# A change to a kernel

A Trainium2 kernel in raw Bass. Each change is traced through the code before it is run; then its result is given, and at the end why.

## The inputs

From the reference program:

~~~python
D_MODEL = 2048
BATCH = 1
SEQ = 256
DEPTH = 1
HEAD_DIM = 64
ATTN_HEADS = D_MODEL // 128
KV_HEADS = ATTN_HEADS // 4
Q_DIM = ATTN_HEADS * HEAD_DIM
KV_DIM = KV_HEADS * HEAD_DIM
WINDOW = 128
ATTN_BLOCK = 128
ROPE_THETA = 10000.0
D_INNER = D_MODEL
SSM_HEAD_DIM = 64
SSM_HEADS = D_INNER // SSM_HEAD_DIM
SSM_GROUPS = 4
D_STATE = 128
CONV_WIDTH = 4
CHUNK = 128
CONV_DIM = D_INNER + 2 * SSM_GROUPS * D_STATE
FFN_HIDDEN = -(-(8 * D_MODEL) // (3 * 256)) * 256
PLE_DIM = 256
IN_DIM = Q_DIM + 2 * KV_DIM + D_INNER + CONV_DIM + SSM_HEADS + 2 * D_MODEL
NORM_EPS = 1e-6
SSM_NORM_EPS = 1e-5
ATTN_WIDTH = D_MODEL // 2
N_Q_HEADS = ATTN_WIDTH // HEAD_DIM
N_KV_HEADS = N_Q_HEADS // 4
GQA_GROUP = N_Q_HEADS // N_KV_HEADS
N_BRANCH = 3
CMP_LEN = 32
CMP_STRIDE = 16
CMP_OVERLAP = CMP_LEN // CMP_STRIDE
SLC_LEN = 64
SLC_TOPK = 16
WINDOW_2 = 512
Q_BLOCK = 64
CONV_CHANNELS = D_MODEL - ATTN_WIDTH
CONV_TAPS = 31
D_MIX = ATTN_WIDTH + CONV_CHANNELS
FFN_CONV_TAPS = 3
def setup_inputs(seed=0):
    out = dict(first_inputs(seed))
    for name, value in second_inputs(seed + 1).items():
        if name != "x":
            out[name + "_2"] = value
    return out
def setup_inputs(seed=0):
    import zlib
    import numpy as np
    out = dict(_drawn_inputs(seed))
    spreads = {}
    factors = {'conv_b': 3.386,
     'd_skip': 3.203,
     'sinks': 7.612,
     'g_ple': 6.527,
     'mix_norm_g_2': 5.321,
     'cmp_pos_2': 2.846,
     'conv_b_2': 20.484,
     'conv_ln_g_2': 18.064,
     'conv_ln_b_2': 37.871,
     'ffn_norm_g_2': 3.89,
     'ffn_conv_b_2': 22.066,
     'final_norm_g_2': 22.075}
    for name, (base, spread) in spreads.items():
        noise = np.random.default_rng([zlib.crc32(name.encode()), seed]).standard_normal(out[name].shape)
        drawn = base * np.exp(spread * noise) if base else spread * noise
        out[name] = __import__('jax').numpy.asarray(drawn.astype(out[name].dtype))
    for name, factor in factors.items():
        out[name] = (out[name] * factor).astype(out[name].dtype)
    return out
~~~

## The kernel

This version passes the check below. Parts that the changes do not touch are left out, as marked.

~~~python
from collections import deque
import numpy as np
import concourse.bass as bass
from concourse import mybir
F32 = mybir.dt.float32
F32R = mybir.dt.float32r
I32 = mybir.dt.int32
ALU = mybir.AluOpType
ACT = mybir.ActivationFunctionType
AXX = mybir.AxisListType.X
ADD, SUB, MUL, MAX, MIN = ALU.add, ALU.subtract, ALU.mult, ALU.max, ALU.min
P = 128
T = 256
# ... lines 14 to 16 left out
NEG = -1e30
NSUB = 4
NRAW = 4
NHL = 5
LEAD = 4
# ... lines 22 to 28 stand in the diff
VOFF = {}
_o = 0
for _n, _w in VECS:
# ... lines 32 to 37 stand in the diff
        self.n = len(names) or 1
        self.place = {s: j + 1 for j, s in enumerate(names)}
    def at(self, i, s=None):
        return i * self.n + (self.place[s] if s is not None else self.n)
class Lane:
    def __init__(self, plan):
        self.plan, self.todo, self.live, self.width = plan, deque(), [], 1
# ... lines 45 to 55 left out
        for stage in list(self.live):
# ... lines 57 to 69 left out
def stage(name, i, n, late=0, gaps=()):
    out = [None] * late
    for ph in range(n):
        out.append(ph)
        if ph in gaps:
            out.append(None)
    return (name, i, out)
class Unit:
    def __init__(self, w, row0, nk, c0, rhs, ev, i, nc=256, more=0, nat=False, gens=(), gens2=(), before=(), mid=(),
                 banks=(0, 1, 2), pace=1, hold=0, k0=0, mode="one"):
        self.w, self.row0, self.nk, self.c0, self.rhs, self.ev, self.i = w, row0, nk, c0, rhs, ev, i
        self.nc, self.nat, self.gens, self.gens2 = nc, nat, list(gens), list(gens2)
        self.mode, self.more = mode, more
        self.before, self.mid, self.banks, self.pace, self.hold, self.k0 = before, mid, banks, pace, hold, k0
def attn1_stage(t, late):
    return stage("attn1", t, 4, late, (1, 2))
def attn2_stage(t, late):
    return stage("attn2", t, 9, late)
def all_units():
    us = []
    add = lambda *p, **k: us.append(Unit(*p, **k))
    order = lambda i: "turn" if i else "joint"
# ... lines 92 to 98 stand in the diff
    for i in range(12):
        add("w_in", 0, 16, 3584 + 256 * i, "U1", "ev_xbc", i, mode="full" if i < FULL_XBC else "turn",
            gens2=[stage("conv4", i, 3)] + ([stage("dt", 0, 2)] if i == 0 else []))
    for i in range(8):
        add("w_in", 0, 16, 6688 + 256 * i, "U1", "ev_ga", i, mode="turn", before=("all",) if i == 0 else (),
            gens=[stage("ssd", g, 6) for g in range(4)] if i == 0 else (), pace=2)
# ... lines 105 to 128 left out
    for i in range(8):
        add("w_ple_gate", 0, 16, 256 * i, "P1H", "ev_pg", i, mode=order(i), mid=(("norm", 3, 0),) if i == 0 else (),
            hold=HOLD if i == 0 else 0, banks=wide)
    def ca_cg(i, mode="full", mid=(), **k):
        add("w_in_2", 0, 16, 2608 + 256 * i, "U2", "ev_ca", i, mode=mode, mid=mid[:1] if i else mid, **k)
        add("w_in_2", 0, 16, 3632 + 256 * i, "U2", "ev_cg", i, mode=mode, banks=k.get("banks", (0, 1, 2)),
            mid=(("load_w1", 0, 0),) if i == 0 else (), gens=[stage("full_u2", 0, 4)] if i == 0 else [],
# ... lines 136 to 142 stand in the diff
    ca_cg(0, "one", (("load_pos", 0, 0), ("join", 0, 0)), hold=HOLD)
    add("w_in_2", 0, 16, 1024, "U2", "ev_cmp", 0, mode="full", mid=(("load_w1", 1, 0),),
        gens=[stage("compress", 0, 3, 1)])
    add("w_in_2", 0, 16, 1280, "U2", "ev_cmp", 1, mode="full", mid=(("load_bias", 0, 0),),
        gens=[stage("compress", 1, 3, 1)])
# ... lines 148 to 153 left out
    q2(0, before=("side", 2))
# ... lines 155 to 179 left out
        u.bank, u.turn = b, (0, 1)
# ... lines 181 to 195 left out
    at, size = [], {}
# ... lines 197 to 201 left out
def make_plan(us):
    plan = []
    subs = pieces(us)
    side, conv = Lane(plan), Lane(plan)
    for s in range(NRAW):
        plan.append(("fetch", s, 0))
    nf, ns = NRAW, 0
# ... lines 209 to 225 left out
    held, later = [], []
# ... lines 227 to 268 left out
def hybrid_block_kernel(nc, a, out):
    units = all_units()
    plan, subs = make_plan(units)
    w_at, _ = weight_places(units, subs)
    BASE = 16512
    top = [BASE]
    def place(name, shape, dt=F32, at=None):
        n = 4
        for s in shape[1:]:
            n *= s
        if at is None:
            at = top[0]
            top[0] += (n + 31) // 32 * 32
        return nc.alloc_sbuf_tensor_at(name, shape, dt, offset=at)
# ... lines 283 to 289 left out
    at_big = top[0]
    BIGt = place("BIGt", [P, 22, 512], F32R)
    H = place("H", [P, 16, T])
# ... lines 293 to 299 stand in the diff
    SQA = place("SQA", [P, 2, T])
    Z = [place("Z0", [P, 2, 286]), place("Z1", [P, 2, 286])]
# ... lines 302 to 309 left out
    CBI = place("CBI", [P, 30, 16])
# ... lines 311 to 319 left out
    sc = at_big + 16384
# ... lines 321 to 326 left out
    RO = place("RO", [P, 2, 2, T], at=sc + 18432)
    PI = place("PI", [P, T], I32, at=sc + 22528)
    XD = place("XD", [P, 2, 512], at=sc + 8192)
    XDS = place("XDS", [P, 512], at=sc + 12288)
    STG = place("STG", [P, 512], at=sc + 14336)
    BNC = place("BNC", [P, 3, P], at=sc + 16384)
# ... lines 333 to 341 stand in the diff
    bg = at_big + 32768
    VN2 = place("VN2", [P, 2, 2, T], at=bg)
# ... lines 344 to 356 left out
    ZC = Z + [Z2, Z3]
    PPT = place("PPT", [P, 2, T], at=at_ch)
# ... lines 359 to 370 stand in the diff
    def two(ap):
        return ap.unsqueeze(1).broadcast_to([ap.shape[0], 2, ap.shape[1]])
# ... lines 373 to 376 left out
    def bank(b):
        return PS[:, b, :].rearrange("p (m t) -> p m t", m=2)
# ... lines 379 to 414 left out
    def steps(name, *names):
        return Steps(nc, name, *names)
# ... lines 417 to 426 stand in the diff
    pad, blank = steps("pad"), steps("blank")
# ... lines 428 to 441 left out
    sq_a, sq_d = steps("squared"), steps("squares_added")
# ... lines 443 to 449 stand in the diff
    evq_d, evk_d, evv_a = steps("ev_q"), steps("ev_k"), steps("ev_v", "c0", "c1")
    a1_pe = [steps(f"attn1_pe{u}", "sc", "tr", "o") for u in range(2)]
    a1_d = [steps(f"attn1_d{u}", "mask", "m0", "m1", "nm", "es", "den", "rc") for u in range(2)]
# ... lines 453 to 470 left out
    pg_d, pg_a, sqb_a, sqb_d = steps("ple_d", "a", "c", "h"), steps("ple_a"), steps("final_squares", "m0", "m1"), steps(
# ... lines 472 to 478 stand in the diff
        "compress_a")
# ... lines 480 to 514 left out
    for kind, i, ph in plan:
# ... lines 516 to 524 left out
    def sync_program(e):
        for i in (0, 2):
            src = a["xT"][512 * i:512 * (i + 1), :].rearrange("(t p) n -> p t n", p=P)
            e.dma_start(H[:, 4 * i:4 * i + 4, :], src).then_inc(x_in[i], 16)
        for kind, s, _ in plan:
            if kind == "load_w1":
# ... lines 531 to 539 stand in the diff
            src = a[units[subs[s][0]].w][w_at[s]:w_at[s] + P * w].rearrange("(p f) -> p f", p=P)
            if s >= NRAW:
                if s - NRAW in split_no:
                    e.wait_ge(split_lo.sem, split_no[s - NRAW] + 1)
                else:
                    e.wait_ge(sub_done.sem, s - NRAW + 1)
            e.dma_start(RAW[s % NRAW][:, 0:w], src).then_inc(raw_in[s % NRAW], 16)
# ... lines 547 to 549 left out
        e.wait_ge(stored, 8 * 16)
# ... lines 551 to 564 stand in the diff
        def load_pos(i, ph):
            e.wait_ge(sub_done.sem, end_of("ev_h", 23))
            for b in BLK:
                e.memset(b[:, :, :], 0.0).then_inc(blank.sem)
            e.dma_start(PSC[0:64, :, :], a["cmp_posT"]).then_inc(pos_k_in, 16)
            e.dma_start(PSC[64:128, :, :], a["cmp_posT"]).then_inc(pos_v_in, 16)
        def join(i, ph):
# ... lines 572 to 583 stand in the diff
    def tensor_program(e):
        def mm(o, l, r, start=True, stop=True):
            return e.matmul(o, l, r, start=start, stop=stop, skip_group_check=True)
# ... lines 587 to 589 left out
        def emptied(n):
            u = units[n]
            if u.mode in ("joint", "turn") and u.join is not None:
                e.wait_ge(joined.sem, joined.at(u.join))
# ... lines 594 to 611 left out
        def sub(s, _):
# ... lines 613 to 620 left out
            if u.mode == "full":
# ... lines 622 to 630 left out
                tok.then_inc(sub_done.sem)
# ... lines 632 to 637 left out
            for t in range(c):
# ... lines 639 to 674 left out
                if fin:
                    tok.then_inc(sub_done.sem)
        def norm(j, _):
            o = PS[:, 7, :]
            if j == 0:
                e.wait_ge(mats_in, 32)
# ... lines 681 to 687 left out
            mm(o[:, 0:T], mat("ones"), SQA[:, 0, :], True, False)
            mm(o[:, 0:T], mat("ones"), SQA[:, 1, :], False, True)
            for c in range(2):
# ... lines 691 to 712 stand in the diff
        def rope_k(t, ph):
            if ph:
# ... lines 715 to 721 stand in the diff
            for b, n in ((5, "dup"), (6, "rdup")):
                for hp in range(2):
                    tok = mm(PS[:, b, hp * T:(hp + 1) * T], mat(f"{n}{hp}"), KT1[:, t, :])
            tok.then_inc(rk_pe.sem)
        def attn1(t, ph):
# ... lines 727 to 761 left out
        def cums(i, ph):
# ... lines 763 to 769 left out
            mm(o[:, 64:96], mat("ones"), AN[:, 0, :]).then_inc(cum_pe.sem)
        def ssd(g, ph):
# ... lines 772 to 825 left out
        def join(i, _):
# ... lines 827 to 830 left out
            mm(o[:, 0:T], mat("ones"), SQB[:, 0, :], True, False)
            mm(o[:, 0:T], mat("ones"), SQB[:, 1, :], False, True)
            for c in range(2):
# ... lines 834 to 849 stand in the diff
                    e.wait_ge(cmp_d.sem, cmp_d.at(kv, "b11"))
# ... lines 851 to 853 left out
                    else:
                        e.wait_ge(cp_d.sem, cp_d.at(0, "gt"))
# ... lines 856 to 859 left out
            elif kv == 0:
                e.wait_ge(cp_d.sem, cp_d.at(0, "half"))
                e.wait_ge(w2_in, 16)
# ... lines 863 to 866 left out
            else:
                e.wait_ge(cp_d.sem, cp_d.at(1, "half"))
                e.wait_ge(cp_d.sem, cp_d.at(0, "c1"))
# ... lines 870 to 875 left out
        def dup_k2(br, ph):
            if ph:
                return
            e.wait_ge(k2_d.sem, k2_d.at(br))
            if br == 0:
                e.wait_ge(cp_d.sem, cp_d.at(1, "c1"))
# ... lines 882 to 893 left out
        def ln(_, ph):
            o = PS[:, 7, 0:T]
            if ph == 0:
                e.wait_ge(scc_d.sem, 8)
                after_odd(0)
                mm(o, mat("ones"), SCC).then_inc(ln_pe.sem)
            elif ph == 1:
                e.wait_ge(ln_d.sem, ln_d.at(0, "q7"))
                after_odd(1)
                mm(o, mat("ones"), SCC).then_inc(ln_pe.sem)
        def attn2(t, ph):
# ... lines 905 to 929 left out
            if ph == 0:
# ... lines 931 to 934 left out
                elif u:
# ... lines 936 to 942 stand in the diff
                for hh in range(2):
# ... lines 944 to 976 left out
                turn()
# ... lines 978 to 985 stand in the diff
        norm(6, 0)
    def scalar_program(e):
        def af(o, x, f, **k):
            return e.activation(o, x, f, **k)
        e.dma_start(CV[:, :], a["vecs"]).then_inc(cv_in, 16)
# ... lines 991 to 1002 stand in the diff
            if j >= NHL:
                e.wait_ge(sub_done.sem, split_list[j - NHL] + 1)
            af(WH[j % NHL][:, 0:w], RAW[s % NRAW][:, 0:w], ACT.Copy).then_inc(split_hi.sem)
        def far_half(u, o):
            e.wait_ge(sub_done.sem, u.end)
# ... lines 1008 to 1019 left out
        def full_u1(_, ph):
            for k in range(4 * ph, 4 * ph + 4):
                e.wait_ge(A["U1"].lo_made.sem, k + 1)
                e.wait_ge(sq_d.sem, k // 2 + 1)
                af(H[:, k, :], H[:, k, :], ACT.Copy, scale=vec("g_mix", k)).then_inc(full_a["U1"].sem)
        def full_u2(_, ph):
# ... lines 1026 to 1029 left out
            for k in range(4 * ph, 4 * ph + 4):
                e.wait_ge(A["U2"].lo_made.sem, k + 1)
                af(H[:, k, :], H[:, k, :], ACT.Copy, scale=G12[:, k:k + 1]).then_inc(full_a["U2"].sem)
        def ev_q2(n, u):
            if u.i == 3:
                e.wait_ge(h_kept, 8 * 16)
                e.wait_ge(sub_done.sem, u.end)
# ... lines 1037 to 1042 left out
        def seed(i, _):
            x = A["U1"]
            if i == 0:
                e.wait_ge(cv_in, 16)
            e.wait_ge(x_in[i], 16)
            for k in range(4 * i, 4 * i + 4):
                af(x.hi(k), H[:, k, :], ACT.Copy, scale=vec("g_mix", k)).then_inc(x.hi_made.sem)
        def square(j, t, src, buf):
            af(buf[:, :, :], src, ACT.Square).then_inc(sq_a.sem)
# ... lines 1052 to 1055 left out
        def norm(j, _):
            root(j)
        def sum_x(_, ph):
# ... lines 1059 to 1062 left out
        def rotary(_, ph):
            if ph == 2:
                e.wait_ge(rot_d.sem, 9)
                af(SIN[:, :], RO[:, 1, 0, :], ACT.Sin).then_inc(rot_a.sem)
                e.wait_ge(rot_d.sem, ROT["trig_in"])
                af(COS[:, :], RO[:, 0, 1, :], ACT.Sin).then_inc(rot_a.sem)
                e.wait_ge(row_in, 16)
                af(alog, alog, ACT.Exp).then_inc(rot_a.sem)
        def ev_v(n, u):
            e.wait_ge(nrm_d.sem, nrm_d.at(0, "rn"))
            e.wait_ge(sub_done.sem, u.end)
            for c in range(2):
                af(VN[:, c, :], tokens(u, c, 0, T), ACT.Copy, scale=rn(0, c)).then_inc(evv_a.sem)
        def attn1(t, ph):
# ... lines 1077 to 1087 left out
            elif ph == 1:
                e.wait_ge(d.sem, d.at(i, "rc"))
                for hh in range(2):
                    for b, c0, c1 in HALVES:
                        x = SX[:, hh, c0:c1]
                        af(x, x, ACT.Copy, scale=RC[:, hh, b:b + 1]).then_inc(ac.sem)
            elif ph == 2:
                S0 = (3, 6)[u]
                e.wait_ge(pe.sem, pe.at(i, "tr"))
                if i:
                    e.wait_ge(pe.sem, pe.at(i - 1, "o"))
# ... lines 1099 to 1106 stand in the diff
            if ph:
                return
            e.wait_ge(dt_d.sem, dt_d.at(0, "s3"))
            af(NAT[:, 5], NAT[:, 4], ACT.Exp, scale=-1.0).then_inc(dt_a.sem)
        def cums(_, ph):
# ... lines 1112 to 1114 left out
        def conv4(i, ph):
# ... lines 1116 to 1120 left out
            elif ph == 2:
                e.wait_ge(c4_d.sem, c4_d.at(i, "tc"))
                dst = XS[:, 2 * i:2 * i + 2, :] if i < 8 else BCT[:, 2 * (i - 8):2 * (i - 8) + 2, :]
                af(dst, TC[:, :, :], ACT.Copy, scale=0.5).then_inc(c4_a.sem)
        def ssd(g, ph):
# ... lines 1126 to 1136 left out
            if ph == 0:
# ... lines 1138 to 1142 left out
                af(BNC[:, :, :].rearrange("p a b -> p (a b)"), PS[:, 5, 0:384], ACT.Copy).then_inc(ssd_a.sem)
            elif ph == 1:
                e.wait_ge(ssd_pe.sem, ssd_pe.at(g, "st"))
                af(STG[:, :], PS[:, 5, :], ACT.Copy).then_inc(ssd_a.sem)
# ... lines 1147 to 1210 left out
        def ev_h(n, u):
# ... lines 1212 to 1219 left out
            elif i < 24:
                if i == 16:
                    e.wait_ge(sub_done.sem, end_of("ev_h", 7))
# ... lines 1223 to 1241 left out
        def hidden(i, x, first, second):
            e.wait_ge(*first)
            if i == 0:
                e.wait_ge(sub_done.sem, second[0])
            elif i == 11:
                e.wait_ge(sub_done.sem, second[1])
            for k in (2 * i, 2 * i + 1):
                af(x.hi(k % 22), TC[:, k - 2 * i, :], ACT.Copy, scale=0.5).then_inc(x.hi_made.sem)
# ... lines 1250 to 1258 left out
        def load_p(_, __):
            x = A["PH"]
            e.wait_ge(p_in, 16)
            for k in range(2):
                af(x.hi(k), PPT[:, k, :], ACT.Copy).then_inc(x.hi_made.sem)
        def ev_pp(n, u):
            i = u.i
            e.wait_ge(sub_done.sem, u.end)
            af(PR[:, 2 * i:2 * i + 2, :], bank(u.bank), ACT.Copy).then_inc(pp_a.sem)
        def ev_pg(n, u):
# ... lines 1269 to 1281 left out
            if i == 0:
                e.wait_ge(sub_done.sem, end_of("ev_h", 23))
            for k in (2 * i, 2 * i + 1):
                af(x.hi(k), H[:, k, :], ACT.Copy, scale=G12[:, k:k + 1]).then_inc(x.hi_made.sem)
        def join(_, __):
            root(4)
            ta = TA[:, :, :].rearrange("p a b -> p (a b)")[:, 0:T + 2]
            e.wait_ge(jn_d.sem, jn_d.at(0, "eps"))
# ... lines 1290 to 1300 stand in the diff
            af(TA[:, :, :], TA[:, :, :], ACT.Tanh, scale=0.5).then_inc(cg_a.sem)
        def compress(kv, ph):
            if ph == 1:
                e.wait_ge(cp_d.sem, cp_d.at(kv, "gt"))
                if kv:
                    e.wait_ge(cp_pe.sem, cp_pe.at(0, "w2"))
                af(GCM[:, :], GTM[:, :], ACT.Tanh, scale=0.5).then_inc(cp_a.sem)
        def ev_v2(n, u):
            br = u.i
            e.wait_ge(jn_d.sem, jn_d.at(0, "ru"))
            e.wait_ge(sub_done.sem, u.end)
            if br == 0:
                e.wait_ge(cp_pe.sem, cp_pe.at(1, "w1"))
            for c in range(2):
                af(VN2[:, br, c, :], tokens(u, c, 0, T), ACT.Copy, scale=RU[:, T + c:T + c + 1]).then_inc(v2_a.sem)
# ... lines 1316 to 1319 left out
        def attn2(t, ph):
# ... lines 1321 to 1324 left out
            def exps(br):
                e.wait_ge(d.sem, d.at(i, f"m1{br}"))
# ... lines 1327 to 1330 left out
            def scale(br):
                e.wait_ge(d.sem, d.at(i, f"rg{br}1"))
                for hh in range(2):
                    for b, c0, c1 in HALVES:
                        x = SX[:, hh, c0:c1]
                        af(x, x, ACT.Copy, scale=RC[:, hh, b:b + 1]).then_inc(ac.sem)
            def turned(br):
                e.wait_ge(pe.sem, pe.at(i, f"tr{br}"))
# ... lines 1339 to 1344 left out
                af(PT[:, :, :], PS[:, S0:S0 + 2, 0:384], ACT.Copy).then_inc(ac.sem)
# ... lines 1346 to 1355 left out
            elif ph == 5:
                e.wait_ge(pe.sem, pe.at(i, "trc"))
                e.wait_ge(pe.sem, pe.at(i, "o0"))
                af(PT[0:15, :, 0:256], PS[0:15, S0:S0 + 2, 0:256], ACT.Copy).then_inc(ac.sem)
# ... lines 1360 to 1362 left out
            elif ph == 8:
                x = A["MXA"]
                if t == 0:
                    e.wait_ge(cp_pe.sem, cp_pe.at(1, "w2"))
# ... lines 1367 to 1371 left out
        def ln(_, ph):
# ... lines 1373 to 1380 left out
            def swish(c):
# ... lines 1382 to 1386 left out
                if 0 < c < 9:
                    e.wait_ge(ln_d.sem, ln_d.at(0, f"z{c - 1}"))
                    af(x.hi(c - 1), TC[:, (c - 1) % 2, :], ACT.Copy, scale=0.5).then_inc(x.hi_made.sem)
# ... lines 1390 to 1444 left out
        ends_of_units = dict(ev_q=ev_q, ev_q2=ev_q2, ev_k=ev_k, ev_xbc=ev_xbc, ev_oa=ev_oa, ev_v=ev_v, ev_ga=ev_ga, ev_z=ev_z, ev_gs=ev_gs, ev_os=ev_os, ev_h=ev_h,
                             ev_g1=ev_g1, ev_u1=ev_u1, ev_pp=ev_pp, ev_pg=ev_pg, ev_cg=ev_cg, ev_v2=ev_v2,
                             ev_g2=ev_g2, ev_u2=ev_u2, ev_fin=ev_fin)
        def evac(n, _):
            u = units[n]
            if u.ev in ends_of_units:
# ... lines 1451 to 1457 stand in the diff
                todo[kind](i, ph)
        root(6)
    def vector_program(e):
# ... lines 1461 to 1468 left out
        def split(s, _):
# ... lines 1470 to 1472 left out
        def join_halves(u, o):
            e.wait_ge(far_out.sem, far_out.at(u.join))
# ... lines 1475 to 1477 left out
            e.wait_ge(joined.sem, joined.at(u.join))
# ... lines 1479 to 1482 left out
        def seed(i, _):
# ... lines 1484 to 1496 left out
        def norm(j, _, eps=1e-6):
# ... lines 1498 to 1502 left out
        def sum_x(_, ph):
            for t in (2 * ph, 2 * ph + 1):
                gather(0, t, (TB, TC)[t % 2])
        def rotary(_, ph):
            ang, kk, r0 = RO[:, 0, 0, :], RO[:, 0, 1, :], RO[:, 1, 0, :]
            big = 12582912.0
            c1, c2 = 6.25, 0.033203125
            c3 = float(np.float32(np.round((2 * np.pi - c1 - c2) * 2 ** 27) / 2 ** 27))
            c4 = float(np.float32(2 * np.pi - c1 - c2 - c3))
            if ph == 0:
                e.wait_ge(pos_in, 16)
                e.tensor_copy(ang, PI[:, :]).then_inc(rot_d.sem)
                e.wait_ge(rot_d.sem, 1)
                ts(ang, ang, vec("invf"), None, MUL).then_inc(rot_d.sem)
                e.wait_ge(rot_d.sem, 2)
                ts(kk, ang, float(np.float32(1 / (2 * np.pi))), big, MUL, ADD).then_inc(rot_d.sem)
                e.wait_ge(rot_d.sem, 3)
                ts(kk, kk, -big, None, ADD).then_inc(rot_d.sem)
            elif ph == 1:
                src = ang
                for n, c in enumerate((c1, c2, c3, c4)):
                    e.wait_ge(rot_d.sem, 4 + n)
                    stt(r0, kk, -c, src, MUL, ADD).then_inc(rot_d.sem)
                    src = r0
                lim = 3.1415925
                e.wait_ge(rot_d.sem, 8)
                ts(r0, r0, lim, -lim, MIN, MAX).then_inc(rot_d.sem)
            else:
                e.wait_ge(rot_d.sem, 9)
                ts(kk, r0, -1.0, None, MUL).then_inc(rot_d.sem)
                e.wait_ge(rot_d.sem, 10)
                tt(kk, kk, r0, MAX).then_inc(rot_d.sem)
                e.wait_ge(rot_d.sem, 11)
                ts(kk, kk, -1.0, float(np.float32(np.pi / 2)), MUL, ADD).then_inc(rot_d.sem)
# ... lines 1537 to 1548 stand in the diff
            o = QT[:, 2 * u.i:2 * u.i + 2, :]
            join_halves(u, o)
            stt(o, o, 0.125, two(rb(0)), MUL, MUL).then_inc(evq_d.sem)
        def rope_q(i, ph):
            o, x = QT[:, 2 * i:2 * i + 2, :], RO[:, 0, :, :]
            if ph:
# ... lines 1555 to 1561 stand in the diff
                tt(o, o, two(COS[:, :]), MUL).then_inc(rq_d.sem)
# ... lines 1563 to 1567 left out
        def rope_k(t, ph):
            if ph:
# ... lines 1570 to 1575 left out
                tt(x, bank(5), two(COS[:, :]), MUL).then_inc(rk_d.sem)
                tt(y, bank(6), two(SIN[:, :]), MUL).then_inc(rk_d.sem)
                e.wait_ge(rk_d.sem, rk_d.at(t, "y"))
                tt(KDU[:, 2 * t:2 * t + 2, :], x, y, ADD).then_inc(rk_d.sem)
        def attn1(t, ph):
# ... lines 1581 to 1584 left out
            if ph == 0:
                if t == 0:
                    e.wait_ge(mask_in, 16)
# ... lines 1588 to 1591 left out
                e.wait_ge(pe.sem, pe.at(i, "sc"))
                tt(SX[:, :, :], PS[:, S0:S0 + 2, 0:384], two(MK1[:, :]), ADD).then_inc(d.sem)
                e.wait_ge(d.sem, d.at(i, "mask"))
# ... lines 1595 to 1607 left out
        def ev_v(n, u):
            e.wait_ge(nrm_d.sem, nrm_d.at(0, "rn"))
            e.wait_ge(row_in, 16)
# ... lines 1611 to 1644 left out
        def cums(_, ph):
# ... lines 1646 to 1685 left out
        def ssd(g, ph):
# ... lines 1687 to 1695 left out
                tt(dk[:, :, :], bv, four(mat("negT")), ADD).then_inc(ssd_d.sem)
# ... lines 1697 to 1813 left out
        def load_p(_, __):
# ... lines 1815 to 1839 left out
        def join(_, __):
# ... lines 1841 to 1900 left out
        def compress(kv, ph):
# ... lines 1902 to 1914 left out
                e.wait_ge(cp_pe.sem, cp_pe.at(kv, "w2"))
# ... lines 1916 to 1930 left out
        def dup_k2(br, ph):
# ... lines 1932 to 1941 left out
            e.wait_ge(cp_pe.sem, cp_pe.at(1, "w2"))
# ... lines 1943 to 1973 left out
        def ln(_, ph):
# ... lines 1975 to 2027 left out
        def attn2(t, ph):
# ... lines 2029 to 2033 left out
            def scores(br):
                e.wait_ge(pe.sem, pe.at(i, f"sc{br}"))
                if br == 0:
                    if i:
                        e.wait_ge(pe.sem, pe.at(i - 1, "tr1"))
                    elif u:
# ... lines 2040 to 2046 stand in the diff
                    e.wait_ge(d.sem, d.at(i, f"{s}{br}"))
                    e.tensor_reduce(NM[:, :, b], SX[:, :, c0:c1], AXX, MAX, negate=True).then_inc(d.sem)
            def scale(br):
                e.wait_ge(ac.sem, ac.at(i, f"e{br}3"))
                e.reciprocal(RC, DEN).then_inc(d.sem)
                e.wait_ge(d.sem, d.at(i, f"rc{br}"))
                if br == 0:
                    e.wait_ge(gt_d.sem, gt_d.at(0, "half"))
                for hh in range(2):
                    tt(RC[:, hh, :], RC[:, hh, :], GAT[:, :, 3 * (2 * t + hh) + 1 + br], MUL).then_inc(d.sem)
# ... lines 2057 to 2082 left out
                e.wait_ge(d.sem, d.at(i, "cc"))
# ... lines 2084 to 2095 left out
        def ev_add(n, u):
# ... lines 2097 to 2102 left out
            e.wait_ge(sub_done.sem, u.end)
            tt(h, h, bank(u.bank), ADD).then_inc(add_d.sem)
# ... lines 2105 to 2134 left out
        def ev_fin(n, u):
# ... lines 2136 to 2138 left out
            e.wait_ge(sub_done.sem, u.end)
# ... lines 2140 to 2144 left out
        ends_of_units = dict(ev_q=ev_q, ev_k=ev_k, ev_v=ev_v, ev_xbc=ev_xbc, ev_ga=ev_ga, ev_oa=ev_oa, ev_z=ev_z,
                             ev_gs=ev_gs, ev_os=ev_os, ev_h=ev_h, ev_g1=ev_g1, ev_u1=ev_u1, ev_pg=ev_pg, ev_ca=ev_ca,
                             ev_cg=ev_cg, ev_cmp=ev_cmp, ev_k2=ev_k2, ev_q2=ev_q2, ev_v2=ev_v2, ev_add=ev_add,
                             ev_g2=ev_g2, ev_u2=ev_u2, ev_fin=ev_fin)
        def evac(n, _):
# ... lines 2150 to 2156 stand in the diff
            if kind in todo:
                todo[kind](i, ph)
        norm(6, 0)
# ... lines 2160 to 2178 left out
def _cols(v):
    v = np.asarray(v)
    return v.reshape(-1, P).T
def _taps(w):
# ... lines 2183 to 2193 stand in the diff
    rot = np.zeros((P, P), np.float32)
    for m in range(P):
        if m % 64 < 32:
            rot[m + 32, m] = -1.0
        else:
            rot[m - 32, m] = 1.0
    dup = []
    for hp in range(2):
        e = np.zeros((P, P), np.float32)
        e[hp * 64 + i % 64, i] = 1.0
        dup.append(e)
# ... lines 2205 to 2234 stand in the diff
    at, size = weight_places(us, subs)
    flat = {w: np.empty(s, np.float32) for w, s in size.items()}
    for (n, ms, k, c), o in zip(subs, at):
# ... lines 2238 to 2242 left out
        if u.more:
            piece = np.concatenate([rows[:, c0:c0 + 256], rows[:, u.more:u.more + nc - 256]], 1)
        flat[u.w][o:o + piece.size].reshape(P, c, nc)[:] = piece.reshape(c, P, nc).transpose(1, 0, 2)
    return flat
def kernel(**inputs):
# ... lines 2248 to 2254 stand in the diff
        dsk=dsk, g_ffn=_cols(x["g_ffn"][0]), g_ple=_cols(x["g_ple"][0]), g_fin=_cols(x["g_final"]),
        gm2=_cols(x["mix_norm_g_2"][0]), cw2=_taps(x["conv_w_2"][0]), cb2=_cols(x["conv_b_2"][0]),
        lng=_cols(x["conv_ln_g_2"][0]), lnb=_cols(x["conv_ln_b_2"][0]), gf2=_cols(x["ffn_norm_g_2"][0]),
        fcw=_taps(x["ffn_conv_w_2"][0]), fcb=_cols(x["ffn_conv_b_2"][0]), gfin2=_cols(x["final_norm_g_2"]),
        invf=invf)
    arrays = {
        "xT": x["x"][0].T,
        "pT": x["p"][0, 0].T,
        "positions": x["positions"].reshape(1, 256),
        "mats": mats,
# ... lines 2265 to 2272 stand in the diff
        "cmp_w2": x["cmp_w2_2"][0],
    }
# ... lines 2275 to 2284 left out
~~~

## The check

Each version is built for the chip and then run in the instruction-level simulator with its race detector on. The run must end, and the outputs must be finite and agree with the reference within bounds. A version can fail by a data race, a semaphore race, a deadlock, NaN or inf, wrong values, a read of memory that it has not written, or a refusal by the build. The simulator fills memory that was never written with NaN and refuses most reads of bytes that still belong to an earlier tile.

## Change 1, to the kernel above

~~~diff
--- before.py
+++ after.py
@@ -22,7 +22,7 @@
 HOLD = 2
 LATE = 3
 FULL_XBC = 7
-MATS = ["rot", "rdup0", "rdup1", "triu", "negT", "dup0", "dup1", "anti", "ident", "ones"]
+MATS = ["rot", "rdup0", "rdup1", "triu", "negT", "dup0", "dup1", "ident", "ones"]
 VECS = [("g_mix", 16), ("cw", 96), ("cb", 24), ("g_ssd", 16), ("dsk", 16), ("g_ffn", 16), ("g_ple", 16),
         ("gm2", 16), ("cw2", 248), ("g_fin", 16), ("cb2", 8), ("lng", 8), ("lnb", 8), ("gf2", 16),
         ("fcw", 264), ("fcb", 88), ("gfin2", 16), ("invf", 1)]
@@ -32,6 +32,14 @@
     VOFF[_n] = (_o, _w)
     _o += _w
 NVEC = _o
+def _bucket(dist):
+    n = np.maximum(dist, 0)
+    nf = np.maximum(n, 1).astype(np.float32)
+    large = 16 + (np.log(nf / np.float32(16)) / np.float32(np.log(8.0)) * np.float32(16)).astype(np.int32)
+    return np.where(n < 16, n, np.minimum(large, 31))
+_ends = [d for d in range(17, 257) if d == 256 or _bucket(np.array(d)) != _bucket(np.array(d - 1))]
+RUNS = [(int(_bucket(np.array(a))), a, b - a) for a, b in zip([16] + _ends, _ends)]
+N_LOOKUPS = len(RUNS) + 3
 class Steps:
     def __init__(self, nc, name, *names):
         self.sem = nc.alloc_semaphore(name)
@@ -92,7 +100,7 @@
     wide = (0, 1, 2, 3)
     for i in range(4):
         add("w_in", 0, 16, 256 * i, "U1", "ev_q", i, mode=order(i), mid=(("norm", 0, 0),) if i == 0 else (), hold=2 if i == 0 else 0,
-            gens=([stage("rotary", 0, 3), stage("biases", 0, 2)] if i == 0 else []) + [stage("rope_q", i, 2)])
+            gens=([stage("rotary", 0, 3)] if i == 0 else []) + [stage("rope_q", i, 2)])
     add("w_in", 0, 16, 1024, "U1", "ev_k", 0, mode="turn", gens2=[stage("full_u1", 0, 4)], gens=[stage("rope_k", 0, 2), stage("rope_k", 1, 2)])
     add("w_in", 0, 16, 1280, "U1", "ev_v", 0, nc=288, more=6656, nat=True, mode="nat",
         gens=[2] + [attn1_stage(t, LATE if t == 1 else 0) for t in range(8)] + [1, stage("cums", 0, 2)])
@@ -136,7 +144,7 @@
             gens2=[stage("conv31", i, 11)] + ([stage("ln", 0, 7)] if i == 3 else []))
     def k2(br):
         add("w_in_2", 0, 16, 1536 + 512 * br, "U2", "ev_k2", br, mode="full", before=("side",),
-            gens=[stage("dup_k2", br, 2)] + ([stage("turn_bias", 0, 4)] if br else []))
+            gens=[stage("dup_k2", br, 2)])
     def q2(i, **k):
         add("w_in_2", 0, 16, 256 * i, "U2", "ev_q2", i, mode="full", gens2=[stage("scc", 0, 1), stage("scc", 1, 1)] if i == 0 else [],
             gens=[attn2_stage(2 * i, 0), attn2_stage(2 * i + 1, 2 if i == 0 else 0)], banks=(0, 1), **k)
@@ -293,7 +301,8 @@
     at_x = top[0]
     ROW = place("ROW", [P, 80])
     RB = [place("RB0", [P, T + 2])]
-    M9 = place("M9", [P, 8, P])
+    M7 = place("M7", [P, 7, P])
+    NEGT = place("NEGT", [16, P])
     CV = place("CV", [P, NVEC])
     RB.append(place("RB1", [P, T + 2]))
     M2 = place("M2", [P, 2, P])
@@ -333,9 +342,6 @@
     DEC = [place(f"DEC{i}", [P, 4, P], at=sc + 17920 + 2048 * i) for i in range(2)]
     CXE = [place(f"CXE{i}", [P, 4, P], at=sc + 22016 + 2048 * i) for i in range(2)]
     ECS = place("ECS", [P, 4, P], at=sc + 26112)
-    C33 = place("C33", [33, 400], at=at_big)
-    OHC = place("OHC", [33, 3840], at=sc + 12288)
-    RV = place("RV", [16, 384], at=at_big + 2048)
     BM = place("BM", [P, 16, T], at=at_ch)
     Q2 = place("Q2", [P, 8, T], at=at_ch + 16384)
     KD2 = place("KD2", [P, 2, 4, T], at=at_ch + 24576)
@@ -359,12 +365,13 @@
     PHL = place("PHL", [P, 2, 512], F32R, at=at_ch + 2048)
     PR = place("PR", [P, 16, T], at=at_ch + 8192)
     PS = nc.alloc_psum_tensor("PS", [P, 8, 512], F32)
-    scratch = nc.dram_tensor("bias_rows", [16, 384], F32).ap()
+    by_dist = nc.dram_tensor("bias_by_distance", [512, 16], F32).ap()
+    by_head = nc.dram_tensor("bias_by_head", [16, 512], F32).ap()
     kept = nc.dram_tensor("kept_h", [P, 16 * T], F32).ap()
     outv = out.rearrange("(t p) n -> p t n", p=P)
     def mat(n):
         i = MATS.index(n)
-        return M9[:, i, :] if i < 8 else M2[:, i - 8, :]
+        return M7[:, i, :] if i < 7 else M2[:, i - 7, :]
     def vec(n, i=0, w=1):
         o = VOFF[n][0] + i
         return CV[:, o:o + w]
@@ -417,10 +424,11 @@
     def dma(name):
         return nc.alloc_semaphore("landed_" + name)
     raw_in = [dma(f"raw{i}") for i in range(NRAW)]
-    cv_in, mats_in, mask_in, row_in, pos_in, c33_in = (dma(n) for n in ("cv", "mats", "mask", "row", "pos", "c33"))
+    cv_in, mats_in, mask_in, row_in, pos_in = (dma(n) for n in ("cv", "mats", "mask", "row", "pos"))
     x_in = [dma(f"x{i}") for i in range(4)]
-    ohc_in, rows_out, bmr_in, p_in, pos_k_in, pos_v_in, w2_in = (
-        dma(n) for n in ("ohc", "bias_rows", "bmr", "p", "pos_lo", "pos_hi", "w2"))
+    dist_out, head_out, cbi_in, bm_in, p_in, pos_k_in, pos_v_in, w2_in = (
+        dma(n) for n in ("by_distance", "by_head", "cbi", "bm", "p", "pos_lo", "pos_hi", "w2"))
+    neg_made = steps("neg_made")
     w1_in = [dma("w1k"), dma("w1v")]
     stored = dma("out")
     split_hi, split_lo, sub_done = steps("split_hi"), steps("split_lo"), steps("sub_done")
@@ -443,7 +451,6 @@
     nrm_pe, nrm_d, nrm_a = steps("norm_sums"), steps("norm_d", "ms", "rn"), steps("norm_root")
     rot_d, rot_a = steps("rotary_d"), steps("rotary_a", "sin", "cos", "aex")
     ROT = {"trig_in": 12, "nsk": 13, "g12": 14}
-    bias_pe, bias_d = steps("bias_pe", "bt", "ct"), steps("bias_d", "rv", "cbi")
     rq_pe, rq_d = steps("rope_q_pe"), steps("rope_q_d", "x", "y", "q")
     rk_pe, rk_d = steps("rope_k_pe"), steps("rope_k_d", "x", "y", "kd")
     far_out, joined = steps("far_out"), steps("halves_joined")
@@ -472,7 +479,6 @@
         "final_squares_added")
     jn_pe, jn_d, jn_a = steps("join_pe"), steps("join_d", "rr", "ms", "eps", "rec", "ru"), steps("join_root")
     sh_d, rx_a = steps("scaled_h"), steps("rx_kept")
-    tb_pe, tb_a = steps("turn_bias_pe"), steps("turn_bias_a", "b0", "b1")
     ca_d, cg_d, cg_a = steps("conv_a_d"), steps("conv_gate_d", "a", "c", "z"), steps("conv_gate_a")
     cmp_d = steps("compress_in", "k", "b00", "b01", "b10", "b11")
     cp_pe, cp_d, cp_a = steps("compress_pe", "w1", "w2"), steps("compress_d", "gt", "g", "half", "c0", "c1"), steps(
@@ -531,9 +537,9 @@
                 e.wait_ge(sub_done.sem, end_of("ev_pg", 7))
                 e.dma_start(W1[s][:, :, :].rearrange("p l e -> p (l e)"), a["cmp_w1"][s]).then_inc(w1_in[s], 16)
             elif kind == "load_bias":
-                e.wait_ge(rows_out, 16)
+                e.wait_ge(head_out, 16 * N_LOOKUPS)
                 e.wait_ge(pg_d.sem, pg_d.at(7, "c"))
-                e.dma_start(BM[:, :, :], bass.AP(scratch.tensor, 0, [[1, P], [384, 16], [1, T]])).then_inc(bmr_in, 16)
+                e.dma_start(BM[:, :, :], bass.AP(by_head.tensor, 127, [[-1, P], [512, 16], [1, T]])).then_inc(bm_in, 16)
             if kind != "fetch":
                 continue
             w = words(s)
@@ -551,14 +557,24 @@
     def pool_program(e):
         for z in Z:
             e.memset(z[:, :, 0:30], 0.0).then_inc(pad.sem)
-        def rotary(i, ph):
-            if ph == 2:
-                e.wait_ge(rot_a.sem, rot_a.at(0, "cos"))
-                e.dma_start(OHC[:, :], a["ohc"]).then_inc(ohc_in, 16)
-        def biases(i, ph):
-            if ph == 1:
-                e.wait_ge(bias_d.sem, bias_d.at(0, "rv"))
-                e.dma_start(scratch, RV[:, :]).then_inc(rows_out, 16)
+        e.memset(NEGT[:, :], NEG).then_inc(neg_made.sem)
+        def lookup():
+            rel, relr = a["rel"].tensor, a["rel_turned"].tensor
+            e.wait_ge(neg_made.sem, 1)
+            for j in range(2):
+                e.dma_start(bass.AP(by_dist.tensor, 2048 * j, [[P, 16], [1, P]]), NEGT[:, :]).then_inc(dist_out, 16)
+                e.dma_start(by_head[:, 256 + P * j:256 + P * (j + 1)], NEGT[:, :]).then_inc(head_out, 16)
+            e.dma_start(by_dist[256:272, :], a["rel"][0:16, :]).then_inc(dist_out, 16)
+            e.dma_start(by_head[:, 240:256], a["rel_turned"][:, 16:32]).then_inc(head_out, 16)
+            for b, d0, n in RUNS:
+                e.dma_start(by_dist[256 + d0:256 + d0 + n, :], bass.AP(rel, 16 * b, [[0, n], [1, 16]])).then_inc(
+                    dist_out, 16)
+                e.dma_start(by_head[:, 256 - d0 - n:256 - d0], bass.AP(relr, 31 - b, [[32, 16], [0, n]])).then_inc(
+                    head_out, 16)
+            e.wait_ge(dist_out, 16 * N_LOOKUPS)
+            for c in range(15):
+                src = bass.AP(by_dist.tensor, (256 - 16 * c - 31) * 16, [[16, P], [P * 16, 2], [1, 16]])
+                e.dma_start(CBI[:, :, :].rearrange("p (b n) h -> p b n h", b=2)[:, :, c, :], src).then_inc(cbi_in, 16)
         def load_p(i, ph):
             e.wait_ge(sub_done.sem, end_of("ev_u1", 21))
             e.dma_start(PPT[:, :, :], a["pT"].rearrange("(t p) n -> p t n", p=P)).then_inc(p_in, 16)
@@ -572,12 +588,15 @@
             e.dma_start(W2[:, 0:2, :], a["cmp_w2"].rearrange("k d e -> d k e")).then_inc(w2_in, 16)
         def evac(n, _):
             u = units[n]
+            if u.ev == "ev_v":
+                e.wait_ge(sub_done.sem, u.end)
+                lookup()
             if u.ev == "ev_xbc" and u.i == FULL_XBC - 1:
                 e.wait_ge(sub_done.sem, u.end)
                 for i in range(2):
                     src = a["xT"][1024 * i:1024 * (i + 1), :].rearrange("(t p) n -> p t n", p=P)
                     e.dma_start(H[:, 8 * i:8 * i + 8, :], src).then_inc(x_again, 16)
-        todo = dict(rotary=rotary, biases=biases, load_p=load_p, load_pos=load_pos, join=join, evac=evac)
+        todo = dict(load_p=load_p, load_pos=load_pos, join=join, evac=evac)
         for kind, i, ph in plan:
             if kind in todo:
                 todo[kind](i, ph)
@@ -691,22 +710,11 @@
                 mm(o[:, T + c:T + c + 1], SQA[:, 0, c * P:(c + 1) * P], mat("ones")[:, 0:1], False, False)
                 tok = mm(o[:, T + c:T + c + 1], SQA[:, 1, c * P:(c + 1) * P], mat("ones")[:, 0:1], False, True)
             tok.then_inc(nrm_pe.sem)
-        def biases(i, ph):
-            if ph:
-                return
-            e.wait_ge(c33_in, 16)
-            mm(PS[0:16, 6, 0:384], C33[:, 384:400], C33[:, 0:384]).then_inc(bias_pe.sem)
-            e.wait_ge(ohc_in, 16)
-            for j in range(30):
-                tok = mm(PS[:, 5, j * 16:(j + 1) * 16], OHC[:, j * P:(j + 1) * P], C33[:, 384:400])
-            tok.then_inc(bias_pe.sem)
         def rope_q(i, ph):
             if ph:
                 return
             e.wait_ge(evq_d.sem, evq_d.at(i))
-            if i == 0:
-                e.wait_ge(bias_d.sem, bias_d.at(0, "rv"))
-            else:
+            if i:
                 e.wait_ge(rq_d.sem, rq_d.at(i - 1, "x"))
             mm(PS[:, 6, 0:T], mat("rot"), QT[:, 2 * i, :])
             mm(PS[:, 6, T:512], mat("rot"), QT[:, 2 * i + 1, :]).then_inc(rq_pe.sem)
@@ -715,7 +723,6 @@
                 return
             e.wait_ge(evk_d.sem, evk_d.at(0))
             if t == 0:
-                e.wait_ge(bias_d.sem, bias_d.at(0, "cbi"))
                 e.wait_ge(rq_d.sem, rq_d.at(3, "x"))
             else:
                 e.wait_ge(rk_d.sem, rk_d.at(t - 1, "y"))
@@ -834,16 +841,6 @@
                 mm(o[:, T + c:T + c + 1], SQB[:, 0, c * P:(c + 1) * P], mat("ones")[:, 0:1], False, False)
                 tok = mm(o[:, T + c:T + c + 1], SQB[:, 1, c * P:(c + 1) * P], mat("ones")[:, 0:1], False, True)
             tok.then_inc(jn_pe.sem)
-        def turn_bias(_, i):
-            if i == 0:
-                e.wait_ge(bmr_in, 16)
-                e.wait_ge(cp_d.sem, cp_d.at(1, "gt"))
-            else:
-                e.wait_ge(tb_a.sem, tb_a.at(i - 1, "b1"))
-            for b in range(2):
-                h = 4 * i + 2 * b
-                tok = mm(PS[:, 3 + b, :], mat("anti"), BM[:, h:h + 2, :])
-            tok.then_inc(tb_pe.sem)
         def compress(kv, ph):
             if ph < 2:
                 if ph == 0:
@@ -936,7 +933,7 @@
                     e.wait_ge(dk_d.sem, dk_d.at(1, "t1"))
                     e.wait_ge(nrm_d.sem, nrm_d.at(4, "ms"))
                 else:
-                    e.wait_ge(tb_a.sem, tb_a.at(3, "b1"))
+                    e.wait_ge(cp_d.sem, cp_d.at(1, "gt"))
                 scores(0)
             elif ph == 1:
                 e.wait_ge(d.sem, d.at(i, "mb0"))
@@ -978,8 +975,8 @@
             elif ph == 8:
                 e.wait_ge(ac.sem, ac.at(i, "pt1"))
                 values(1)
-        todo = dict(sub=sub, norm=norm, biases=biases, rope_q=rope_q, rope_k=rope_k, attn1=attn1, cums=cums, ssd=ssd,
-                    join=join, turn_bias=turn_bias, compress=compress, dup_k2=dup_k2, ln=ln, attn2=attn2)
+        todo = dict(sub=sub, norm=norm, rope_q=rope_q, rope_k=rope_k, attn1=attn1, cums=cums, ssd=ssd,
+                    join=join, compress=compress, dup_k2=dup_k2, ln=ln, attn2=attn2)
         for kind, i, ph in plan:
             if kind in todo:
                 todo[kind](i, ph)
@@ -991,12 +988,11 @@
         for i in (1, 3):
             src = a["xT"][512 * i:512 * (i + 1), :].rearrange("(t p) n -> p t n", p=P)
             e.dma_start(H[:, 4 * i:4 * i + 4, :], src).then_inc(x_in[i], 16)
-        e.dma_start(M9[:, :, :].rearrange("p a b -> p (a b)"), a["mats"][:, 0:8 * P]).then_inc(mats_in, 16)
-        e.dma_start(M2[:, :, :].rearrange("p a b -> p (a b)"), a["mats"][:, 8 * P:]).then_inc(mats_in, 16)
+        e.dma_start(M7[:, :, :].rearrange("p a b -> p (a b)"), a["mats"][:, 0:7 * P]).then_inc(mats_in, 16)
+        e.dma_start(M2[:, :, :].rearrange("p a b -> p (a b)"), a["mats"][:, 7 * P:]).then_inc(mats_in, 16)
         e.dma_start(PI[:, :], a["positions"].partition_broadcast(P)).then_inc(pos_in, 16)
         e.dma_start(ROW[:, :], a["rows"].partition_broadcast(P)).then_inc(row_in, 16)
         e.dma_start(MK1[:, :], a["mask1"]).then_inc(mask_in, 16)
-        e.dma_start(C33[:, :], a["c33"]).then_inc(c33_in, 16)
         def split(s, _):
             w, j = words(s), split_no[s]
             e.wait_ge(raw_in[s % NRAW], 16 * (s // NRAW + 1))
@@ -1099,8 +1095,6 @@
                 af(PT[:, :, :], PS[:, S0:S0 + 2, 0:384], ACT.Copy).then_inc(ac.sem)
             else:
                 x = A["AT"]
-                if t == 0:
-                    e.wait_ge(rows_out, 16)
                 e.wait_ge(pe.sem, pe.at(i, "o"))
                 af(x.hi(t), PS[:, 5, 0:T], ACT.Copy).then_inc(x.hi_made.sem)
         def dt(_, ph):
@@ -1290,11 +1284,6 @@
             af(ta, ta, ACT.Sqrt).then_inc(jn_a.sem)
             e.wait_ge(nrm_d.sem, nrm_d.at(4, "rn"))
             af(RXK[:, :], RX[:, 0:T], ACT.Copy).then_inc(rx_a.sem)
-        def turn_bias(_, i):
-            e.wait_ge(tb_pe.sem, tb_pe.at(i))
-            for b in range(2):
-                h = 4 * i + 2 * b
-                af(BM[:, h:h + 2, :], bank(3 + b), ACT.Copy).then_inc(tb_a.sem)
         def ev_cg(n, u):
             i = u.i
             e.wait_ge(cg_d.sem, cg_d.at(i, "a"))
@@ -1451,7 +1440,7 @@
                 ends_of_units[u.ev](n, u)
         todo = dict(split=split, seed=seed, norm=norm, sum_x=sum_x, rotary=rotary, dt=dt,
                     full_u1=full_u1, full_u2=full_u2, attn1=attn1, cums=cums, conv4=conv4,
-                    ssd=ssd, load_p=load_p, join=join, turn_bias=turn_bias, compress=compress, attn2=attn2, ln=ln,
+                    ssd=ssd, load_p=load_p, join=join, compress=compress, attn2=attn2, ln=ln,
                     evac=evac)
         for kind, i, ph in plan:
             if kind in todo:
@@ -1537,12 +1526,6 @@
                 e.wait_ge(row_in, 16)
                 ts(NSK, sinks, -1.0, None, MUL).then_inc(rot_d.sem)
                 tt(G12[:, :], vec("g_fin", 0, 16), vec("gm2", 0, 16), MUL).then_inc(rot_d.sem)
-        def biases(_, ph):
-            if ph:
-                e.wait_ge(bias_pe.sem, bias_pe.at(0, "bt"))
-                e.tensor_copy(RV[:, :], PS[0:16, 6, 0:384]).then_inc(bias_d.sem)
-                e.wait_ge(bias_pe.sem, bias_pe.at(0, "ct"))
-                e.tensor_copy(CBI[:, :, :].rearrange("p a b -> p (a b)"), PS[:, 5, 0:480]).then_inc(bias_d.sem)
         def ev_q(n, u):
             if u.i == 0:
                 e.wait_ge(nrm_d.sem, nrm_d.at(0, "rn"))
@@ -1555,7 +1538,6 @@
                 e.wait_ge(rq_pe.sem, i + 1)
                 if i == 0:
                     e.wait_ge(rot_a.sem, rot_a.at(0, "aex"))
-                    e.wait_ge(bias_pe.sem, bias_pe.at(0, "ct"))
                 else:
                     e.wait_ge(rq_d.sem, rq_d.at(i - 1, "q"))
                 tt(x, bank(6), two(SIN[:, :]), MUL).then_inc(rq_d.sem)
@@ -2040,7 +2022,8 @@
                         e.wait_ge(jn_d.sem, jn_d.at(0, "ru"))
                         e.wait_ge(rx_a.sem, 1)
                     else:
-                        e.wait_ge(tb_a.sem, tb_a.at(3, "b1"))
+                        e.wait_ge(bm_in, 16)
+                        e.wait_ge(cbi_in, 15 * 16)
                 tt(SX[:, :, 0:128], PS[:, S0:S0 + 2, 0:128], BM[:, 2 * t:2 * t + 2, 128:256], ADD).then_inc(d.sem)
                 tt(SX[:, :, 128:384], PS[:, S0:S0 + 2, 128:384], BM[:, 2 * t:2 * t + 2, :], ADD).then_inc(d.sem)
                 for (b, c0, c1), s in zip(HALVES, ("ma", "mb")):
@@ -2150,7 +2133,7 @@
             u = units[n]
             if u.ev in ends_of_units:
                 ends_of_units[u.ev](n, u)
-        todo = dict(split=split, seed=seed, norm=norm, sum_x=sum_x, rotary=rotary, biases=biases, rope_q=rope_q,
+        todo = dict(split=split, seed=seed, norm=norm, sum_x=sum_x, rotary=rotary, rope_q=rope_q,
                     rope_k=rope_k, attn1=attn1, cums=cums, conv4=conv4, ssd=ssd, load_p=load_p, join=join,
                     dt=dt, scc=scc, compress=compress, dup_k2=dup_k2, conv31=conv31, ln=ln, attn2=attn2, evac=evac)
         for kind, i, ph in plan:
@@ -2183,11 +2166,6 @@
     w = np.asarray(w)
     k, c = w.shape
     return w.reshape(k, c // P, P).transpose(2, 1, 0).reshape(P, -1)
-def _bucket(dist):
-    n = np.maximum(dist, 0)
-    nf = np.maximum(n, 1).astype(np.float32)
-    large = 16 + (np.log(nf / np.float32(16)) / np.float32(np.log(8.0)) * np.float32(16)).astype(np.int32)
-    return np.where(n < 16, n, np.minimum(large, 31))
 def _constants():
     i = np.arange(P)
     eye = np.eye(P, dtype=np.float32)
@@ -2205,30 +2183,14 @@
     rdup = [(rot[:, hp * 64 + i % 64]).copy() for hp in range(2)]
     triu = (i[:, None] <= i[None, :]).astype(np.float32)
     negt = np.where(i[:, None] <= i[None, :], 0.0, NEG).astype(np.float32)
-    mats = [rot, rdup[0], rdup[1], triu, negt, dup[0], dup[1], eye[::-1], eye, np.ones((P, P), np.float32)]
+    mats = [rot, rdup[0], rdup[1], triu, negt, dup[0], dup[1], eye, np.ones((P, P), np.float32)]
     mats = np.ascontiguousarray(np.concatenate(mats, 1))
     cur = np.where(i[None, :] <= i[:, None], 0.0, NEG)
     prev = np.where(i[None, :] > i[:, None], 0.0, NEG)
     mask1 = np.concatenate([cur, prev, cur], 1).astype(np.float32)
-    dist = 255 - np.arange(384)
-    oh = np.zeros((33, 384), np.float32)
-    for c, d in enumerate(dist):
-        if d >= 0:
-            oh[_bucket(np.array(d)), c] = 1.0
-        else:
-            oh[32, c] = NEG
-    ohc = np.zeros((33, 2, 15, P), np.float32)
-    for b in range(2):
-        for n in range(15):
-            for q in range(P):
-                d = b * P + q - (16 * n + 31)
-                if d >= 0:
-                    ohc[_bucket(np.array(d)), b, n, q] = 1.0
-                else:
-                    ohc[32, b, n, q] = NEG
     invf = (np.float32(10000.0) ** (-np.arange(32, dtype=np.float32) * np.float32(2.0) / np.float32(64))).astype(
         np.float32)
-    return mats, mask1, oh, ohc.reshape(33, -1), invf[i % 32][:, None]
+    return mats, mask1, invf[i % 32][:, None]
 def _stream(x):
     us = all_units()
     subs = pieces(us)
@@ -2248,7 +2210,7 @@
     import concourse.bacc as bacc
     from concourse.bass_utils import run_bass_kernel_spmd
     x = {k: np.asarray(v) for k, v in inputs.items()}
-    mats, mask1, oh, ohc, invf = _constants()
+    mats, mask1, invf = _constants()
     dsk = np.repeat(x["d_skip"][0], 64).reshape(16, P).T
     parts = dict(
         g_mix=_cols(x["g_mix"][0]), cw=_taps(x["conv_w"][0]), cb=_cols(x["conv_b"][0]), g_ssd=_cols(x["g_ssd"][0]),
@@ -2265,8 +2227,8 @@
         "mask1": mask1,
         "vecs": np.concatenate([parts[n] for n, _ in VECS], 1),
         "rows": np.concatenate([x["sinks"][0], x["dt_bias"][0], x["a_log"][0]])[None, :],
-        "c33": np.concatenate([oh, np.concatenate([x["rel_bias_2"], np.ones((1, 16), np.float32)], 0)], 1),
-        "ohc": ohc,
+        "rel": x["rel_bias_2"],
+        "rel_turned": x["rel_bias_2"][::-1].T,
         **_stream(x),
         "cmp_posT": x["cmp_pos_2"][0].transpose(2, 0, 1),
         "cmp_w1": np.tile(x["cmp_w1_2"][0].reshape(2, 32, 64, 64).transpose(0, 2, 1, 3).reshape(2, 64, 2048), (1, 2, 1)),
~~~

### Trace

1. The hunks, in order.
 - `MATS` drops "anti".
 - `_bucket` moves up, and `RUNS` and `N_LOOKUPS` are added at module level.
 - The stages `biases` and `turn_bias` leave the plan.
 - `M9` becomes `M7` plus `NEGT`.
 - `C33`, `OHC` and `RV` go.
 - DRAM `bias_rows` becomes `by_dist` [512,16] and `by_head` [16,512], and `mat` splits at 7.
 - Semaphores `dist_out`, `head_out`, `cbi_in`, `bm_in` and `neg_made` arrive; `c33_in`, `ohc_in`, `rows_out`, `bmr_in`, `bias_*` and `tb_*` go.
 - `load_bias` reads `by_head` with partition step -1.
 - GpSimd gains a memset and `lookup()` at `ev_v`.
 - TensorE, ScalarE and VectorE lose bias work and its waits on banks 3 to 6.
 - The first `attn2` waits change.
 - Host constants are reduced and `rel`, `rel_turned` are added.

2. Matrices. The new order is rot 0, rdup 1-2, triu 3, negT 4, dup 5-6, ident 7, ones 8. `M7[:, i, :] if i < 7 else M2[:, i - 7, :]` gives ident slot 0 and ones slot 1. The host array has 9 blocks; the DMAs take `0:7 * P` and `7 * P:`, so 7 and 2 blocks. Both increment `mats_in`, total 32, as `e.wait_ge(mats_in, 32)` needs. No printed user of "anti" remains.

3. Space. `M9` took 8*128*4 = 4096 bytes. `M7` takes 3584 and `NEGT` 512, also 4096. All later offsets stand.

4. `RUNS`. The factor per bucket is 8^(1/16), about 1.139, so boundaries fall near 18.2, 20.7, 23.6 and so on up to 112.4. First run: bucket 16, distances 16 to 18. Last: bucket 31, distances 113 to 255. That is 16 runs and `N_LOOKUPS` = 19. `dist_out` gets 2 (NEGT) + 1 (rows 0:16) + 16 = 19 DMAs, and `head_out` likewise. Each adds 16, total 304, equal to `16 * N_LOOKUPS`. A wait on the full total admits no partial fill; the Trainium skill's DMA page warns about shared semaphores only for intermediate values.

5. Is `by_dist` fully written? j=0 covers elements 0..2047 and j=1 covers 2048..4095, which is rows 0..255. Rows 256..271 take rel 0..15. The runs cover 272..511 without overlap. Source `[[0, n], [1, 16]]` at 16*b is rel row b. Every row has one writer.

6. Is `by_head` right? Columns 256..511 are NEG. Columns 240..255 take `rel_turned[:, 16:32]`; since `rel_turned[h, j]` = rel[31-j, h], column 240+k holds rel[15-k], and its distance 255-col is 15-k. A run writes columns 256-d0-n to 255-d0, distances d0..d0+n-1, from column 31-b, which is rel[b]. Last run: columns 0..142. Disjoint again.

7. `BM`. The new element (p, h, t) is column 127-p+t. Formerly column p+t was loaded, then multiplied by the reversal, giving 127-p+t. The old constant used `dist = 255 - np.arange(384)`, the same meaning. Extremes: p=127, t=0 gives 0; p=0, t=255 gives 382, below 512. The negative step is on the DRAM side, so the skill's SBUF partition rule does not touch it. The Trainium skill does not say whether a negative outer step is refused; the pattern stays in bounds.

8. `CBI`. The source row is 256-16c-31+p+128b. The old table used d = 128b+q-(16n+31) with the order b, n, q; `(b n)` with b=2 leaves n=15, the same layout. Row range: c=14 gives 1, c=0 with p=127, b=1 gives 480. Fifteen DMAs give 240 = `15 * 16`. Each slot is [P,2,16] on both sides.

9. Does anything read `NEGT` before it is written? `e.memset(NEGT[:, :], NEG).then_inc(neg_made.sem)` precedes `e.wait_ge(neg_made.sem, 1)`, a completion wait. The DRAM reads for `CBI` follow the full `dist_out` wait, and the sync read of `by_head` follows the full `head_out` wait. DMA issue order is not relied on.

10. Operand legality. The `relr` source has innermost `[0, n]`, a repeated source element; destinations name each element once, and the skill allows a source to repeat. It costs one descriptor per element: the largest has 16*143 = 2288, inefficient. These are fp32 to fp32 plain copies on GpSimd. Whether the builder demands a contiguous last dimension is not shown; this remains a residual refusal risk.

11. Removed waits near the start. TensorE `rope_q(0)` loses `bias_d` "rv", which protected bank 6 after the bias product. The product is gone, and it had itself written bank 6 without waiting for an earlier user. `rope_k(0)` loses "cbi", which protected bank 5; bank 6 is still held by `rq_d.at(3, "x")`. VectorE `rope_q(0)` loses "ct": `OHC` spanned sc+12288 to sc+27648, over `RO` at sc+18432. With no `OHC`, the last remaining reader of `RO` is the cosine, closed by `rot_a.at(0, "aex")`, which follows it on ScalarE. `rows_out` before the first `x.hi(t)` protected `RV` in BIGt; it is gone too.

12. Does removing two phases put `rope_q(0)` ahead of its inputs? The lane starts at width 1, so rotary's three phases precede it. Its `evq_d` evacuation is held by 2, and rotary supplies 3. The lane's scheduling body is left out; the later `rope_q(i)` stages stand alone with no such padding.

13. First `attn2`. TensorE `scores(0)` for t=0 writes banks 3 and 4. `turn_bias` wrote these banks after `cp_d.at(1, "gt")`; the new wait is that same one. `dup_k2(0)`, earlier on TensorE, also waits for `cp_d.at(1, "c1")`. VectorE waits `bm_in` 16 and `cbi_in` 240 before reading `BM`; t=1 comes later on the same queue. The dropped `tb_a` wait also ordered VectorE after ScalarE's earlier work. Could `SX` for u=0 overlie something ScalarE still reads? Its placement is left out, so this stays a small doubt.

14. `BM` still overlays `PR`, and the load keeps `e.wait_ge(pg_d.sem, pg_d.at(7, "c"))`. `BM` is no longer rewritten in place, so hazards shrink.

15. Can GpSimd block? `lookup()` waits for `sub_done` at the end of `ev_v`, then its own memset and its own DMAs. It needs nothing from consumers. `x_again` follows on the same queue, later but without a cycle. The sync `load_bias` wait comes far later in the plan.

16. Weighing. The counts, tables, index maps and bank waits all agree. The riskiest new access is the reversed `BM` read of `by_head`, closed by `e.wait_ge(head_out, 16 * N_LOOKUPS)` and by the 0..382 range. What remains is a builder refusal of the step-0 or step -1 patterns, and a hidden overlap that `tb_a` used to order. The forecast is a pass.

Verdict before the run: it passes the check (chance of passing: 77 in 100).

### Result

The version was refused by the build.

~~~text
ValueError: I-1324: neuron-cc cannot compile the DMA traced at kernel.py:542. Its source access pattern on bias_by_head is [[-1, 128], [512, 16], [1, 256]] ([step, count] in elements, after Bass reshaped it to match the other side), starting at element 127. Dim 0 has a step of -1, and only a later dim may step backwards through DRAM. Issue one DMA for each step of dim 0, or copy in forward order and reorder afterwards (a matmul with a flipped identity reverses the partitions of finite values).
  line 2245, in kernel: r = run_bass_kernel_spmd(nc, [feed], core_ids=[0])
~~~

## Why change 1 failed

Another version passed the same check. Against the failing version:

~~~diff
--- before.py
+++ after.py
@@ -367,6 +367,7 @@
     PS = nc.alloc_psum_tensor("PS", [P, 8, 512], F32)
     by_dist = nc.dram_tensor("bias_by_distance", [512, 16], F32).ap()
     by_head = nc.dram_tensor("bias_by_head", [16, 512], F32).ap()
+    by_query = nc.dram_tensor("bias_by_query", [P, 16, 512], F32).ap()
     kept = nc.dram_tensor("kept_h", [P, 16 * T], F32).ap()
     outv = out.rearrange("(t p) n -> p t n", p=P)
     def mat(n):
@@ -426,8 +427,8 @@
     raw_in = [dma(f"raw{i}") for i in range(NRAW)]
     cv_in, mats_in, mask_in, row_in, pos_in = (dma(n) for n in ("cv", "mats", "mask", "row", "pos"))
     x_in = [dma(f"x{i}") for i in range(4)]
-    dist_out, head_out, cbi_in, bm_in, p_in, pos_k_in, pos_v_in, w2_in = (
-        dma(n) for n in ("by_distance", "by_head", "cbi", "bm", "p", "pos_lo", "pos_hi", "w2"))
+    dist_out, head_out, query_out, cbi_in, bm_in, p_in, pos_k_in, pos_v_in, w2_in = (
+        dma(n) for n in ("by_distance", "by_head", "by_query", "cbi", "bm", "p", "pos_lo", "pos_hi", "w2"))
     neg_made = steps("neg_made")
     w1_in = [dma("w1k"), dma("w1v")]
     stored = dma("out")
@@ -537,9 +538,10 @@
                 e.wait_ge(sub_done.sem, end_of("ev_pg", 7))
                 e.dma_start(W1[s][:, :, :].rearrange("p l e -> p (l e)"), a["cmp_w1"][s]).then_inc(w1_in[s], 16)
             elif kind == "load_bias":
-                e.wait_ge(head_out, 16 * N_LOOKUPS)
+                e.wait_ge(query_out, 16 * 8)
                 e.wait_ge(pg_d.sem, pg_d.at(7, "c"))
-                e.dma_start(BM[:, :, :], bass.AP(by_head.tensor, 127, [[-1, P], [512, 16], [1, T]])).then_inc(bm_in, 16)
+                e.dma_start(BM[:, :, :], bass.AP(by_query.tensor, 127, [[16 * 512 - 1, P], [512, 16], [1, T]])).then_inc(
+                    bm_in, 16)
             if kind != "fetch":
                 continue
             w = words(s)
@@ -559,18 +561,24 @@
             e.memset(z[:, :, 0:30], 0.0).then_inc(pad.sem)
         e.memset(NEGT[:, :], NEG).then_inc(neg_made.sem)
         def lookup():
-            rel, relr = a["rel"].tensor, a["rel_turned"].tensor
+            rel = a["rel"].tensor
             e.wait_ge(neg_made.sem, 1)
             for j in range(2):
                 e.dma_start(bass.AP(by_dist.tensor, 2048 * j, [[P, 16], [1, P]]), NEGT[:, :]).then_inc(dist_out, 16)
                 e.dma_start(by_head[:, 256 + P * j:256 + P * (j + 1)], NEGT[:, :]).then_inc(head_out, 16)
             e.dma_start(by_dist[256:272, :], a["rel"][0:16, :]).then_inc(dist_out, 16)
-            e.dma_start(by_head[:, 240:256], a["rel_turned"][:, 16:32]).then_inc(head_out, 16)
+            e.dma_start(by_head[:, 240:256], a["rel_near"]).then_inc(head_out, 16)
             for b, d0, n in RUNS:
                 e.dma_start(by_dist[256 + d0:256 + d0 + n, :], bass.AP(rel, 16 * b, [[0, n], [1, 16]])).then_inc(
                     dist_out, 16)
-                e.dma_start(by_head[:, 256 - d0 - n:256 - d0], bass.AP(relr, 31 - b, [[32, 16], [0, n]])).then_inc(
+                e.dma_start(by_head[:, 256 - d0 - n:256 - d0], a["rel_turned"][:, 31 - b, 0:n]).then_inc(
                     head_out, 16)
+            e.wait_ge(head_out, 16 * N_LOOKUPS)
+            for c in range(8):
+                if c:
+                    e.wait_ge(query_out, 16 * c)
+                e.dma_start(by_query[16 * c:16 * (c + 1), :, 0:384],
+                            bass.AP(by_head.tensor, 0, [[0, 16], [512, 16], [1, 384]])).then_inc(query_out, 16)
             e.wait_ge(dist_out, 16 * N_LOOKUPS)
             for c in range(15):
                 src = bass.AP(by_dist.tensor, (256 - 16 * c - 31) * 16, [[16, P], [P * 16, 2], [1, 16]])
@@ -2228,7 +2236,8 @@
         "vecs": np.concatenate([parts[n] for n, _ in VECS], 1),
         "rows": np.concatenate([x["sinks"][0], x["dt_bias"][0], x["a_log"][0]])[None, :],
         "rel": x["rel_bias_2"],
-        "rel_turned": x["rel_bias_2"][::-1].T,
+        "rel_near": x["rel_bias_2"][15::-1].T,
+        "rel_turned": np.repeat(x["rel_bias_2"][::-1].T[:, :, None], max(n for _, _, n in RUNS), 2),
         **_stream(x),
         "cmp_posT": x["cmp_pos_2"][0].transpose(2, 0, 1),
         "cmp_w1": np.tile(x["cmp_w1_2"][0].reshape(2, 32, 64, 64).transpose(0, 2, 1, 3).reshape(2, 64, 2048), (1, 2, 1)),
~~~

The changed `load_bias` reads DRAM with `bass.AP(by_head.tensor, 127, [[-1, P], [512, 16], [1, T]])`. Its source dim 0 is [-1, 128], pairing partition p of `BM` with element 127-p. The rule comes from the message: in a DMA source in DRAM, dim 0 may not have a step of -1, and only a later dim may step backwards. Bounds were never the problem, since within one head the columns run from 0 to 382 of 512. The old code read `[[1, P], [384, 16], [1, T]]` forwards and reversed partitions with the "anti" matmul in `turn_bias`, which this change deleted.

The repair cures it. It writes 128 copies of the table into `by_query` [128, 16, 512] and reads with dim-0 step `16 * 512 - 1` = 8191 from element 127. Element 127 + 8191p + 512h + t is copy p, head h, column 127-p+t, so the value is unchanged and dim 0 steps forward. Eight DMAs fill the copies, and `query_out` reaches 16 * 8 = 128 before the load. Columns 0 to 383 are filled and 382 is the highest read. The repair also replaces the `[0, n]` innermost source with a host-repeated `rel_turned`; the message does not mention that pattern.

On a chip. The build refuses this version, so no program exists and nothing reaches a chip.

The trace in hindsight. Step 7 had the faulty line in hand. It worked out 127-p+t correctly, cleared the SBUF partition rule and the bounds, and wrote "The Trainium skill does not say whether a negative outer step is refused". It then ended on "the pattern stays in bounds", and step 16 still forecast a pass. Being in bounds does not make a step legal for the compiler. The printed code gave a hint: the passing kernel loaded forwards and spent an "anti" matrix, eight matmuls and a whole stage on the reversal, a costly detour if a -1 partition step were available. That hint called for a higher weight on refusal, though it does not prove the rule.

Step 10 left the zero-step innermost source as an equal doubt; the message names only the -1. Step 12 counts a hold of 2 against rotary's three phases, but the lane code is left out, so it proves no order. The other counts, 19 lookups, 304 and 240, recount correctly. No second fault was named.

To carry over. When a change replaces an on-chip partition reversal with a DMA that reads DRAM backwards, write out the access pattern and check the sign of dim 0's step as well as its bounds: a step of -1 there is refused by the build.
